# A change to a kernel

A Trainium2 kernel in Tile. Each change is traced through the code before it is run; then its result is given, and at the end why.

## The inputs

From the reference program:

~~~python
D_MODEL = 1024
BATCH = 1
SEQ = 256
DEPTH = 2
GRID_W = 64
CTX_LEN = 256
EPS = 1e-6
N_MOD = 6
N_BRANCH = 3
GLA_HEADS = 4
GLA_DK = 64
GLA_DV = 128
GLA_RANK = 16
GLA_TAU = 16.0
GLA_CHUNK = 64
GLA_SCALE = GLA_DK ** -0.5
FNET_GROUPS = 4
FNET_GROUP_W = 128
SWA_HEADS = 8
SWA_KV_HEADS = 2
SWA_HEAD_DIM = 64
SWA_GROUP = SWA_HEADS // SWA_KV_HEADS
WINDOW = 128
ROPE_BASE = 10000.0
AXIS_DIM = SWA_HEAD_DIM // 2
MOE_GROUPS = 4
MOE_EXPERTS_PER_GROUP = 4
MOE_EXPERTS = MOE_GROUPS * MOE_EXPERTS_PER_GROUP
MOE_TOPK = 2
D_EXPERT = 512
GLA_QK_W = GLA_HEADS * GLA_DK
GLA_V_W = GLA_HEADS * GLA_DV
FNET_W = FNET_GROUPS * FNET_GROUP_W
SWA_Q_W = SWA_HEADS * SWA_HEAD_DIM
SWA_KV_W = SWA_KV_HEADS * SWA_HEAD_DIM
IN_SIZES = [GLA_QK_W, GLA_V_W, SWA_KV_W, SWA_KV_W, GLA_QK_W, GLA_V_W, FNET_W, SWA_Q_W, N_BRANCH * D_MODEL]
IN_COLS = sum(IN_SIZES)
kernel_name = "hybrid_gla_fourier_swa_hmoe_dit"
_drawn_inputs = setup_inputs
def setup_inputs(seed: int = 0) -> dict:
    key = jax.random.key(seed)
    ks = jax.random.split(key, 24)
    D = D_MODEL
    def nrm(k, shape, s):
        return jax.random.normal(k, shape, jnp.float32) * s
    return {
        'x': nrm(ks[0], (BATCH, SEQ, D), 1.0),
        'c': nrm(ks[1], (BATCH, D), 1.0),
        'ctx': nrm(ks[2], (BATCH, CTX_LEN, D), 1.0),
        'c_ctx': nrm(ks[3], (D,), 1.0),
        'w_ada': nrm(ks[4], (DEPTH, D, N_MOD * D), 0.5 * D ** -0.5),
        'b_ada': nrm(ks[5], (DEPTH, N_MOD * D), 0.02),
        'g_mix': 1.0 + nrm(ks[6], (DEPTH, D), 0.05),
        'g_ffn': 1.0 + nrm(ks[7], (DEPTH, D), 0.05),
        'w_in': nrm(ks[8], (DEPTH, D, IN_COLS), D ** -0.5),
        'w_decay_down': nrm(ks[9], (DEPTH, 2, D, GLA_RANK), D ** -0.5),
        'w_decay_up': nrm(ks[10], (DEPTH, 2, GLA_RANK, GLA_QK_W), GLA_RANK ** -0.5),
        'b_decay': nrm(ks[11], (DEPTH, 2, GLA_QK_W), 0.5),
        'g_gla': 1.0 + nrm(ks[12], (DEPTH, GLA_DV), 0.05),
        'sink': nrm(ks[13], (DEPTH, SWA_HEADS), 0.5),
        'w_pa': nrm(ks[14], (DEPTH, GLA_V_W, D), GLA_V_W ** -0.5),
        'w_pb': nrm(ks[15], (DEPTH, FNET_W, D), FNET_W ** -0.5),
        'w_pc': nrm(ks[16], (DEPTH, SWA_Q_W, D), SWA_Q_W ** -0.5),
        'w_out': nrm(ks[17], (DEPTH, D, D), D ** -0.5),
        'w_router_group': nrm(ks[18], (DEPTH, D, MOE_GROUPS), D ** -0.5),
        'w_router_expert': nrm(ks[19], (DEPTH, D, MOE_EXPERTS), D ** -0.5),
        'w1': nrm(ks[20], (DEPTH, MOE_EXPERTS, D, D_EXPERT), D ** -0.5),
        'w3': nrm(ks[21], (DEPTH, MOE_EXPERTS, D, D_EXPERT), D ** -0.5),
        'w2': nrm(ks[22], (DEPTH, MOE_EXPERTS, D_EXPERT, D), D_EXPERT ** -0.5),
        'g_final': 1.0 + nrm(ks[23], (D,), 0.05),
    }
def setup_inputs(seed=0):
    import zlib
    import numpy as np
    out = dict(_drawn_inputs(seed))
    spreads = {}
    factors = {'g_gla': 5.601, 'sink': 37.416}
    for name, (base, spread) in spreads.items():
        noise = np.random.default_rng([zlib.crc32(name.encode()), seed]).standard_normal(out[name].shape)
        drawn = base * np.exp(spread * noise) if base else spread * noise
        out[name] = __import__('jax').numpy.asarray(drawn.astype(out[name].dtype))
    for name, factor in factors.items():
        out[name] = (out[name] * factor).astype(out[name].dtype)
    return out
~~~

## The kernel

This version passes the check below. Parts that the changes do not touch are left out, as marked.

~~~python
from contextlib import ExitStack
from itertools import chain
import numpy as np
import concourse.bass as bass
import concourse.tile as tile
from concourse import mybir
F32 = mybir.dt.float32
F32R = mybir.dt.float32r
BF = mybir.dt.bfloat16
I32 = mybir.dt.int32
U8 = mybir.dt.uint8
AF = mybir.ActivationFunctionType
OP = mybir.AluOpType
AX = mybir.AxisListType
PSUM = bass.MemoryType.PSUM
DRAM = bass.MemoryType.DRAM
P = 128
D = 1024
KD = 8
SEQ = 256
EPS = 1e-6
NE = 16
CAP = (128, 96)
RING = (6, 6)
ONCE = (0, 2)
AHEADG = 2
ROWS = ("0w123w", "w01w")
FE = 512
NCOL = 5888
C_KA, C_VA, C_KC, C_VC, C_QA, C_RA, C_UB, C_QC, C_G = 0, 256, 768, 896, 1024, 1280, 1792, 2304, 2816
LEVELS = [64, 32, 16, 8, 4, 2, 1, 0]
NEG = -1.0e30
BIGI = 4096.0
V_BADA, V_GMIX, V_GGLA, V_BDEC = 0, 16, 24, 25
# ... lines 35 to 84 left out
def ts(i, n):
    return slice(i * n, (i + 1) * n)
class Net:
    def __init__(self, tc, io, ctx, dbg):
        self.tc, self.io, self.ctx, self.dbg = tc, io, ctx, dbg
        self.nc = tc.nc
    def dump(self, name, ap):
        if name in self.dbg:
            self.nc.sync.dma_start(self.dbg[name], ap)
    def pool(self, stack, name, bufs=1, space=None, side=None):
        kw = {} if space is None else {"space": space}
        if space is not DRAM:
            kw["reuse_waits"] = "tile"
        if side is not None:
            kw["side"] = side
        return stack.enter_context(self.tc.tile_pool(name=name, bufs=bufs, **kw))
    def setup(self):
# ... lines 102 to 108 left out
        self.ident = kp.tile([P, P], F32, name="ident")
        nc.scalar.dma_start(self.ident, io["k_ident"])
        self.zero = kp.tile([P, P], F32, name="zero")
        nc.gpsimd.memset(self.zero, 0.0)
        self.nhalf = kp.tile([P, 16], F32, name="nhalf")
        nc.vector.memset(self.nhalf, -0.5)
        self.x = kp.tile([P, 4, D], F32, name="x")
        self.pri, self.hold, self.later, self.pre = None, [], [], None
        self.modd = [self.dr.tile([4, 2, D], F32, name=f"modd{l}") for l in range(2)]
    def setup_late(self):
        nc, io, kp = self.nc, self.io, self.kp
        def ld(name, key, shape, dt=F32):
            t = kp.tile(shape, dt, name=name)
            nc.sync.dma_start(t, io[key])
            return t
# ... lines 124 to 126 left out
        self.lmask = kp.tile([P, len(LEVELS) - 1, P], U8, name="lmask")
        self.iota = ld("iota", "k_iota", [P, P])
        self.small = ld("small", "k_small", [P, 32])
        self.sink = kp.tile([P, 2, 8], F32, name="sink")
        nc.sync.dma_start(self.sink, io["sink"].rearrange("l h -> (l h)").partition_broadcast(P)
                          .rearrange("p (l h) -> p l h", l=2))
        self.identb = kp.tile([P, P], BF, name="identb")
        nc.vector.tensor_copy(self.identb, self.ident)
        self.onesb = kp.tile([P, P], BF, name="onesb")
        nc.vector.memset(self.onesb, 1.0)
        self.trilb = kp.tile([P, P], BF, name="trilb")
        self.wmask = kp.tile([P, 2, SEQ], BF, name="wmask")
        self.iotab = kp.tile([P, P], BF, name="iotab")
# ... lines 140 to 142 left out
        tr = tp.tile([P, P], F32, name="tr")
        nc.sync.dma_start(tr, io["k_tril"])
        nc.vector.tensor_copy(self.trilb, tr)
        lm = tp.tile([P, len(LEVELS) - 1, P], F32, name="lm")
        nc.sync.dma_start(lm, io["k_lmask"])
        nc.vector.tensor_copy(self.lmask, lm)
        wm = tp.tile([P, 2, SEQ], F32, name="wm")
# ... lines 150 to 152 left out
    def psum(self, tag, bufs):
        return self.ps.tile([P, 512], F32, name=tag, tag=tag, bufs=bufs)
    def pA(self):
        return self.psum("pa", 2)
    def pF(self):
        return self.psum("pf", 1)
    def c1(self):
        return self.psum("c1", 2)
    def c2(self):
        return self.psum("c2", 2)
    def c3(self):
        return self.psum("c3", 1)
    def mm3s(self, out, ops):
        mm = self.nc.tensor.matmul
        for i, (lh, ll, rh, rl) in enumerate(ops):
            mm(out, lh, rh, start=(i == 0), stop=False)
            mm(out, lh, rl, start=False, stop=False)
        for i, (lh, ll, rh, rl) in enumerate(ops):
            mm(out, ll, rh, start=False, stop=(i == len(ops) - 1))
    def mm3(self, out, lh, ll, rh, rl, start, stop):
        mm = self.nc.tensor.matmul
        mm(out, lh, rh, start=start, stop=False)
        mm(out, lh, rl, start=False, stop=False)
        self.mm = mm(out, ll, rh, start=False, stop=stop)
    def wload(self, src, k, c, t=None):
        t = self.raw.tile([P, 2048], F32, name="wraw") if t is None else t
        v = t[:, :k * c].rearrange("p (k c) -> p k c", k=k)
        self.wd = self.nc.sync.dma_start(v, src.rearrange("(k p) c -> p k c", p=P))
        return v
    def held(self):
        so = ExitStack()
        for i in self.hold:
            so.enter_context(self.tc.issue_after(i.ins))
        return so
    def split(self, v, a, b, n=1):
        nc = self.nc
        so = self.held()
        h = self.hl.tile([P, 1024], F32R, name="whi")
        l = self.hl.tile([P, 1024], F32R, name="wlo")
# ... lines 192 to 199 left out
    def evict_hl(self, hi, lo, src):
        self.nc.scalar.activation(hi, src, AF.Copy)
        self.nc.vector.tensor_sub(lo, src, hi.bitcast(F32))
    def load_x(self):
        for t in range(4):
            src = self.io["x"] if t < 2 else self.io["ctx"]
            self.nc.sync.dma_start(self.x[:, t, :], src[0, ts(t % 2, P), :])
    def load_c(self):
# ... lines 208 to 210 left out
        cr = tp.tile([P, P], F32, name="v")
# ... lines 212 to 214 left out
        th = tp.tile([P, P], F32, name="th")
# ... lines 216 to 220 left out
        self.cT = kp.tile([P, KD, 32], F32, name="cT")
        nc.vector.memset(self.cT, 0.0)
        nc.vector.tensor_copy(self.cT[:, :, 0:2], ps[:, 0:16].rearrange("p (v k) -> p k v", v=2))
        self.sel = kp.tile([P, 2], F32, name="sel")
# ... lines 225 to 227 left out
        self.mod = [kp.tile([P, 16, 2], F32, name=f"mod{l}") for l in range(2)]
        self.gm = [kp.tile([P, KD, 2], F32, name=f"gm{l}") for l in range(2)]
    def load_vecs(self):
# ... lines 231 to 234 left out
        for l in range(2):
            v = tp.tile([P, P], F32, name="v")
            nc.vector.memset(v, 0.0)
            def row(r, ap, n):
                nc.scalar.dma_start(v[r:r + n, :], ap.rearrange("(a b) -> a b", b=P))
# ... lines 240 to 245 left out
            vt = kp.tile([P, 32], F32, name=f"vec{l}")
# ... lines 247 to 249 left out
    def ada(self, pool, l, chunks, bufs=2, alt=False):
        nc = self.nc
        w = self.io["w_ada"][l]
        for ch in chunks:
            ps = self.pA() if alt else self.pF()
            n = 4 if alt else 2
            for h in range(KD // n):
                v = pool.tile([P, n, 512], F32, name="adaw", bufs=bufs)
# ... lines 258 to 265 left out
            sb = pool.tile([P, 512], F32, name="adasb", bufs=2 if alt else 1)
# ... lines 267 to 277 left out
            br = pool.tile([2, 2, 512], F32, name="adab")
# ... lines 279 to 288 left out
    def mod_bcast(self, pool, l, kind, ns, name):
        return self.mod_rows(pool.tile([P, ns * D], F32, name=name), l, kind, ns)
    def mod_rows(self, t, l, kind, ns):
        t = t[:, :ns * D].rearrange("p (s d) -> p s d", s=ns)
        for s in range(ns):
            self.nc.sync.dma_start(t[:, s, :], self.modd[l][kind, s].partition_broadcast(P))
        return t
    def ada_gain(self, l):
        self.nc.vector.scalar_tensor_tensor(
            self.gm[l], self.mod[l][:, 8:16, :], 1.0,
            self.vec[l][:, V_GMIX:V_GMIX + 8][:, :, None].to_broadcast([P, KD, 2]),
            op0=OP.add, op1=OP.mult)
    def rsqrt_cols(self, tp, ss, n, scale, r=None):
        nc = self.nc
        r = tp.tile([P, n], F32, name="rsr", bufs=2) if r is None else r
        nc.vector.tensor_scalar(r, ss, scale, EPS, op0=OP.mult, op1=OP.add)
        self.pw = nc.gpsimd.tensor_tensor(r, r, self.nhalf[:, 0:n], op=OP.pow)
        return r
    def row_rstd(self, tp, t):
        nc = self.nc
        ss = tp.tile([P, 1], F32, name="ss", bufs=2)
        jk = tp.tile([P, D], BF, name="jk", bufs=2)
        self.sq = nc.scalar.activation(jk, self.x[:, t, :], AF.Square, accum_out=ss)
        return self.rsqrt_cols(tp, ss, 1, 1.0 / D)
    def behind(self, ins, first):
        self.tc.add_manual_dep(ins.ins, first.ins.name, mybir.DependencyInfo(
            mybir.DependencyClass.NoSync, mybir.DependencyReason.DATA), reason="issue order")
    def soon(self, t):
        if not self.pri:
            return ExitStack()
        return self.tc.high_priority(self.tc.cur_priority - self.pri[t])
    def norm_first(self):
# ... lines 321 to 324 left out
        hT = tp.tile([P, KD, 2 * SEQ], F32, name="hT")
        for s in range(2):
            xr = []
            for t in (2 * s, 2 * s + 1):
                r = self.row_rstd(tp, t)
                v = tp.tile([P, D], F32, name="xr", bufs=4)
# ... lines 331 to 366 left out
    def norm_in(self, l):
# ... lines 368 to 370 left out
        for s in range(2):
            xr = []
            for t in (2 * s, 2 * s + 1):
                with self.soon(t + 1):
                    r = self.row_rstd(tp, t)
                    v = tp.tile([P, D], F32, name="xr", bufs=4)
# ... lines 377 to 382 left out
            for k2 in range(4):
# ... lines 384 to 389 left out
                h = tp.tile([P, 2, SEQ], F32, name="hf", bufs=2)
# ... lines 391 to 399 left out
            if s == 0 and self.pri:
                for i, e in self.later:
                    self.behind(i, il if e else ih)
                self.hold.append(ih)
        st.close()
    def proj(self, whi, wlo, T, ps=None, kk=KD, rhi=None, rlo=None):
        ps = self.pA() if ps is None else ps
        rhi = self.hhi if rhi is None else rhi
        rlo = self.hlo if rlo is None else rlo
        self.mm3s(ps[:, :T], [(whi[:, k, :], wlo[:, k, :], rhi[:, k, :T], rlo[:, k, :T]) for k in range(kk)])
        return ps
    def tick(self, n):
        for _ in range(n):
            if next(self.filler, self) is self:
                break
    def win(self, l, c0, n, T, tick=0):
        src = self.io["w_in"][l]
        for i in range(0, n, 2):
            m = min(2, n - i)
            v, pre = self.pre if self.pre else (self.wload(src[:, c0 + i * P:c0 + (i + m) * P], KD, m * P), None)
            self.pre = None
            for j in range(m):
                wh, wl = pre if pre and j == 0 else self.split(v[:, :, ts(j, P)], KD, P)
                yield i + j, self.proj(wh, wl, T)
                self.tick(tick)
    def mixer(self, l, filler):
        nc, io = self.nc, self.io
        T = 2 * SEQ
# ... lines 428 to 432 left out
        self.yb = self.dr.tile([2 * TY, D], F32, name=f"yb{l}")
        def zero_rows():
            v = self.yb.rearrange("(a p) (b c) -> a p b c", p=P, c=P)
            for a in range(2 * nt):
                nc.sync.dma_start(v[a], self.zero[:, None, :].to_broadcast([P, KD, P]))
                yield
# ... lines 439 to 443 left out
        self.hhi = hp.tile([P, KD, T], F32R, name="hhi")
        self.hlo = hp.tile([P, KD, T], F32R, name="hlo")
# ... lines 446 to 464 left out
        wo = self.pool(so, "wo", side="right").tile([P, 2048], F32, name="wraw")
# ... lines 466 to 484 left out
        def half_cols(g):
            if g:
                next(g)
            for p in part:
                next(p, None)
            part[:] = [g]
        for c in range(4):
# ... lines 492 to 499 left out
            def mm_(t, i):
                for k in range(4):
                    self.mm3(ps[t // 2][:, ts(t % 2, 256)], mm[i][0][:, k, ts(t, P)], mm[i][1][:, k, ts(t, P)],
                             wp[i][0][:, k], wp[i][1][:, k], (i, k, t % 2) == (half[0], 0, 0),
                             (i, k, t % 2) == (half[1], 3, 1))
            def done(s):
                tm = op.tile([P, 2, 256], F32, name="tm", bufs=2)
                nc.vector.tensor_tensor(tm, ps[s].rearrange("p (t c) -> p t c", t=2),
                                        g1[:, s, ts(c, 256)][:, None, :].to_broadcast([P, 2, 256]), op=OP.mult)
                xs = self.x[:, 2 * s:2 * s + 2, ts(c, 256)]
                nc.vector.tensor_add(xs, xs, tm)
# ... lines 511 to 530 left out
    def open_y(self):
        self.sy, self.sm = ExitStack(), ExitStack()
        self.yp = self.pool(self.sy, "yp", bufs=2, side="right")
        self.m = self.pool(self.sm, "mp", side="right").tile([P, KD, self.TY], F32, name="m")
    def new_y(self):
        y = self.yp.tile([P, 2, 4, self.TY], F32R, name="y")
        return y[:, 0], y[:, 1]
    def merge(self, br, wp, yhi, ylo):
# ... lines 539 to 542 left out
        for j, ps in self.win(l, C_G + br * D, KD, TY, 3):
            t = sp.tile([P, 512], F32, name="gt")
# ... lines 545 to 556 left out
            else:
                u = sp.tile([P, 512], F32, name="gu")
# ... lines 559 to 567 left out
    def gla(self):
        st = ExitStack()
        nc, io, l, TY = self.nc, self.io, self.l, self.TY
        T = 2 * SEQ
        ns = TY // SEQ
        go = self.pool(st, "glao")
        ong = go.tile([P, ns * 2, 4, P], F32, name="ong")
        ssum = go.tile([P, ns * 2, 4], F32, name="ssum")
# ... lines 576 to 578 left out
        kT = gp.tile([P, 2, T], F32, name="kT")
        qT = gp.tile([P, 2, TY], F32, name="qT")
        def qproj():
            for j, ps in self.win(l, C_QA, 2, TY):
                nc.scalar.activation(qT[:, j, :], ps[:, :TY], AF.Copy, scale=0.125)
        def kproj():
            for j, ps in self.win(l, C_KA, 2, T):
                nc.scalar.activation(kT[:, j, :], ps, AF.Copy)
# ... lines 587 to 593 left out
        wdraw = dp.tile([P, KD, 2, 16], F32, name="wdraw")
        for d in range(2):
            nc.sync.dma_start(wdraw[:, :, d, :], io["w_decay_down"][l, d].rearrange("(k p) r -> p k r", p=P))
        wup = dp.tile([P, 2, 256], F32, name="wup")
# ... lines 598 to 600 left out
        wd = dp.tile([P, KD, P], F32, name="wd")
# ... lines 602 to 607 left out
        z1 = dp.tile([P, T], F32, name="z1")
        nc.scalar.activation(z1, ps, AF.Copy)
        zt, et = [], []
        for d in range(2):
            for hk in range(2):
                pz = self.c1()
                nc.tensor.matmul(pz, wup[:, d, ts(hk, P)], z1, start=True, stop=True)
                z = dp.tile([P, T], F32, name=f"z{d}{hk}")
                nc.scalar.activation(z, pz, AF.Identity,
                                     bias=self.vec[l][:, V_BDEC + 2 * d + hk:V_BDEC + 2 * d + hk + 1])
                e = dp.tile([P, T], F32, name=f"e{d}{hk}")
# ... lines 619 to 625 left out
        for d in range(2):
            for hk in range(2):
                i = 2 * d + hk
                nc.vector.scalar_tensor_tensor(zt[i], zt[i], 0.0, et[i], op0=OP.min, op1=OP.subtract)
                c = gp.tile([P, T], F32, name=f"cum{d}{hk}")
# ... lines 631 to 645 left out
        vt = gp.tile([P, 4, 512], F32, name="vt")
        S = {}
        for d in range(2):
            for hk in range(2):
                S[d, hk] = gp.tile([P, 256], F32, name=f"S{d}{hk}")
        se = ExitStack()
        gq = self.pool(se, "glav")
        for j, ps in self.win(l, C_VA, 4, T):
            vT = gq.tile([P, T], F32, name="vT", bufs=2)
# ... lines 655 to 659 left out
        for d in range(2):
            for hk in range(2):
                c = cum[d, hk]
                last = c[:, T - 1:T] if d == 0 else c[:, SEQ:SEQ + 1]
                kh = gq.tile([P, SEQ], F32, name="kh", bufs=2)
# ... lines 665 to 670 left out
                kht = gq.tile([P, 2, P], F32, name="kht", bufs=2)
# ... lines 672 to 682 left out
        for i in range(2):
            z = gs.tile([P, 2, TY], F32, name=f"Qz{i}")
# ... lines 685 to 688 left out
        def put_q(E, hk):
            nonlocal nq
            z = Qz[nq % 2]
            nq += 1
            for h in range(2):
                r = ts(h, 64)
                if E is None:
                    nc.gpsimd.tensor_scalar(z[r, h, :], qT[r, hk, :], 2.0, 0.0, op0=OP.mult, op1=OP.add)
                else:
                    nc.vector.tensor_mul(z[r, h, :E.shape[-1]], qT[r, hk, :E.shape[-1]], E[r])
            return z
        for hk in range(2):
            A = gs.tile([P, ns, 2, 2, SEQ], F32, name="A")
            cf, cb = cum[0, hk], cum[1, hk]
            for li, m in enumerate([128] + LEVELS):
                if m:
                    nb = TY // (2 * m)
                    DE = gs.tile([P, 2, TY], F32, name="DE", bufs=2)
# ... lines 707 to 719 left out
                    Kt = gs.tile([P, TY], F32, name="Kt", bufs=2)
# ... lines 721 to 746 left out
            for d in range(2):
                E = gs.tile([P, SEQ], F32, name="Ei", bufs=2)
                nc.scalar.activation(E, cum[d, hk][:, 0:SEQ], AF.Exp, scale=1.0 / 16)
                qs.append(put_q(E, hk))
            for t in range(2 * ns):
# ... lines 752 to 766 left out
                for h in range(2):
                    sq = gs.tile([P, P], F32, name="osq", bufs=2)
# ... lines 769 to 776 left out
        for h, ps in self.win(l, C_RA, 4, TY, 3):
            th = go.tile([P, TY], F32, name="rth")
            nc.scalar.activation(th, ps[:, :TY], AF.Tanh, scale=0.5)
            s_ = go.tile([P, TY], F32, name=f"sr{h}")
# ... lines 781 to 787 left out
        hg = gf.tile([P, 1], F32, name="hgg")
        nc.vector.tensor_scalar(hg, self.vec[l][:, V_GGLA:V_GGLA + 1], 0.5, None, op0=OP.mult)
        for h in range(4):
# ... lines 791 to 793 left out
            y = gf.tile([P, TY], F32, name="ya", bufs=2)
# ... lines 795 to 798 left out
    def swa(self, st):
        nc, io, l, TY = self.nc, self.io, self.l, self.TY
        T = 2 * SEQ
        sp = self.pool(st, "swa")
        cos, sin = self.cs[:, 0], self.cs[:, 1]
        qq = sp.tile([P, 4, TY], F32, name="qq")
        kz = [[sp.tile([P, T], F32, name=f"kz{g}{h}") for h in range(2)] for g in range(2)]
        vc = sp.tile([P, 4, P], F32, name="vc")
# ... lines 807 to 811 left out
        def rope(src, dst):
            pr = self.c1()
            nc.tensor.matmul(pr[:, :SEQ], self.rot, src[:, :SEQ], start=True, stop=True)
            a = tp.tile([P, SEQ], F32, name="ra", bufs=2)
            nc.gpsimd.tensor_mul(a, src[:, :SEQ], cos)
            b = tp.tile([P, SEQ], F32, name="rb", bufs=2)
            nc.vector.tensor_mul(b, pr[:, :SEQ], sin)
            nc.vector.tensor_add(dst, a, b)
# ... lines 820 to 822 left out
        kc = tp.tile([P, T], F32, name="kc")
# ... lines 824 to 833 left out
        vT = tp.tile([P, T], F32, name="vcT")
# ... lines 835 to 844 left out
        for i in range(4):
            g = i // 2
            for s in range(TY // SEQ):
                nk = 4 if s == 0 else 2
                pT = []
                for hh in range(2):
                    h = 2 * i + hh
                    kk = kz[g][hh]
                    PT = sp.tile([P, nk, SEQ], F32, name="PT", bufs=3, tag="PT")
                    for qt in range(2):
# ... lines 855 to 862 left out
                        mx = sp.tile([P, 4], F32, name="mx", bufs=3)
# ... lines 864 to 867 left out
                        pe = sp.tile([P, 512], F32, name="pe", bufs=3)
                        sm = sp.tile([P, 4], F32, name="sm", bufs=3)
# ... lines 870 to 888 left out
    def fourier(self, st):
# ... lines 890 to 894 left out
        d0 = tp.tile([P, 256], F32, name="d0")
        nc.sync.dma_start(d0, io["k_dch"])
        ch, cl = fp.tile([P, 256], F32R, name="chh"), fp.tile([P, 256], F32R, name="chl")
        self.evict_hl(ch, cl, d0)
        d1 = tp.tile([P, 2, 2, SEQ], F32, name="d1")
        nc.sync.dma_start(d1, io["k_dseq"])
        sh, sl = fp.tile([P, 2, 2, SEQ], F32R, name="sh"), fp.tile([P, 2, 2, SEQ], F32R, name="sl")
# ... lines 902 to 904 left out
        for g, ps in self.win(l, C_UB, 4, TY, 2):
            uh, ul = fp.tile([P, TY], F32R, name="uh", bufs=2), fp.tile([P, TY], F32R, name="ul", bufs=2)
            self.evict_hl(uh, ul, ps[:, :TY])
            Wh = fp.tile([P, nt, 2, P], F32R, name="Wh", bufs=2)
            Wl = fp.tile([P, nt, 2, P], F32R, name="Wl", bufs=2)
# ... lines 910 to 925 left out
    def router_w(self, pool, l):
        nc, io = self.nc, self.io
        ns = 2 - l
        wr = pool.tile([P, KD, 20], F32, name="wr")
        nc.sync.dma_start(wr[:, :, 0:4], io["w_router_group"][l].rearrange("(k p) g -> p k g", p=P))
        nc.sync.dma_start(wr[:, :, 4:20], io["w_router_expert"][l].rearrange("(k p) g -> p k g", p=P))
        gs = pool.tile([P, 2, 2, KD], F32, name="gs2")
# ... lines 933 to 935 left out
        self.wrg.append(self.kp.tile([P, ns, KD, 20], F32, name=f"wrg{l}"))
        self.bv.append(self.kp.tile([P, ns, 20], F32, name=f"bv{l}"))
        for s in range(ns):
# ... lines 939 to 941 left out
            for k in range(KD):
                sb = pool.tile([P, P], F32, name="sb")
# ... lines 944 to 948 left out
    def moe_pre(self, l, T, ww):
# ... lines 950 to 952 left out
        self.h2b = self.dr.tile([T, D], F32, name=f"h2b{l}")
        self.rings = [self.pool(self.sd, "ra", bufs=RING[l])] * RING[l] + [self.raw] * 2
        self.once = [self.pool(self.sd, "rc", bufs=ONCE[l])] * ONCE[l] if ONCE[l] else []
        if self.once:
            ww.append(self.wload(self.io["w_out"][l][:, ts(3, 256)], KD, 256, self.once[0].tile([P, 2048], F32, name="wraw")))
        self.hp = hp = self.pool(self.sh, "moeh", side="right")
        self.xtr = [hp.tile([P, 2, 2, P], F32, name=f"xtr{i}") for i in range(3)]
        self.g2 = self.mod_bcast(hp, l, 2, ns, "gm2")
        self.h2 = hp.tile([P, nt, D], F32, name="h2")
        self.s2 = self.mod_bcast(hp, l, 1, ns, "sh2")
        self.ssq = hp.tile([P, ns, 2, 4], F32, name="ssq")
        gen = self.pieces_of(l)
        self.pieces = chain([next(gen) for _ in range(RING[l])], gen)
    def ring(self):
        t = self.rings.pop(0)
        self.rings.append(t)
        return t.tile([P, 2048], F32, name="wraw")
    def pieces_of(self, l):
        def up(w, e, c):
            return self.wload(self.io[w][l, e, ts(c, 512), :], 4, 512, self.ring()), 2
        def down(e, c):
            return self.wload(self.io["w2"][l, e, ts(c, 256), :], 2, 1024, self.ring()), 1
        yield up("w1", 0, 0)
        for e in range(NE):
            yield up("w1", e, 1)
            yield up("w3", e, 0)
            yield up("w3", e, 1)
            if e + 1 < NE:
                yield up("w1", e + 1, 0)
            yield down(e, 0)
            yield down(e, 1)
    def splits_of(self):
        n = 5
        for v, a in self.pieces:
            for u in range(2):
                yield self.split(v[:, ts(u, a), :], a, 1024 // a, 4 if n > 3 else 1)
            n = max(1, n - 1)
    def moe_cols(self, c, s):
# ... lines 991 to 999 left out
        for t in range(2):
            jk = hp.tile([P, 256], BF, name="jk", bufs=2)
# ... lines 1002 to 1011 left out
    def moe_rows(self):
# ... lines 1013 to 1015 left out
        lg = self.lg = dp.tile([P, nt, 20], F32, name="lg")
        rr = hp.tile([P, ns, 2], F32, name="rr")
        lv = lg.rearrange("p (s t) c -> p s t c", s=ns)
        pv = self.pl[:, :nt * 20].rearrange("p (s t c) -> p s t c", s=ns, t=2)
        for s in range(ns):
            ss = hp.tile([P, 2], F32, name="ss", bufs=2)
            nc.vector.reduce_sum(ss, self.ssq[:, s], axis=AX.X)
            self.rsqrt_cols(hp, ss, 2, 1.0 / D, rr[:, s])
            for t in range(2):
                h, r = self.h2[:, 2 * s + t], rr[:, s, t:t + 1]
                with ExitStack() if s + t == 0 and ns == 2 else self.tc.issue_after(self.xe.ins):
                    nc.scalar.activation(h, h, AF.Copy, scale=r)
        nc.vector.tensor_tensor(lv, pv, rr[:, :, :, None].to_broadcast([P, ns, 2, 20]), op=OP.mult)
        nc.vector.tensor_tensor(lv, lv, self.bv[self.l][:, :, None, :].to_broadcast([P, ns, 2, 20]), op=OP.add)
        def shift(eng, t, c0, c1):
            h = self.h2[:, t, c0:c1]
            return eng.tensor_add(h, h, self.s2[:, t // 2, c0:c1])
        def rows(t):
            self.hw[t] = nc.sync.dma_start(self.h2b[ts(t, P), :], self.h2[:, t])
        self.hw = {}
        for t in range(nt):
            with ExitStack() if t == 0 and ns == 2 else self.tc.issue_after(self.pw.ins):
                shift(nc.gpsimd, t, 0, D if t < nt - 1 else D // 2)
            if t == nt - 1:
                self.rest = shift(nc.vector, t, D // 2, D)
            rows(t)
    def moe_ahead(self, l):
        n = 2 - l
        y1 = self.pool(self.sd, "rb1", bufs=n, side="right")
        y0 = self.pool(self.sd, "rb0", bufs=n, side="right")
        self.spare = y1
        self.rings[2:2] = self.once[1:] + [y0] * n + [y1] * (n - 1) + self.once[:1]
        gen = self.pieces
        first = [next(gen) for _ in range(len(self.rings) - ROWS[l].count("w"))]
        last = self.wd
        for o in ROWS[l]:
            if o == "w":
                with self.tc.issue_after(last.ins):
                    first.append(next(gen))
                last = self.wd
            else:
                self.behind(self.hw[int(o)], last)
                last = self.hw[int(o)]
        self.pieces = chain(first, gen)
        gen = self.splits_of()
        self.wsp = chain([next(gen) for _ in range(2)], gen)
    def moe(self, l):
        nc, io, tc = self.nc, self.io, self.tc
        T = 2 * SEQ if l == 0 else SEQ
        nt = T // P
        ns, cap = T // SEQ, CAP[l]
        dp, h2b, yb, lg = self.dp, self.h2b, self.yb, self.lg
        gund = self.dr.tile([NE, P, nt], F32, name=f"gund{l}")
        def tl(shape, name, dt=F32):
            return dp.tile(shape, dt, name=name)
        V = nc.vector
        w4 = self.small[:, 0:4][:, None, :].to_broadcast([P, nt, 4])
        w44 = self.small[:, 0:4][:, None, None, :].to_broadcast([P, nt, 4, 4])
        def first_max(src, w, sh, name):
            m = tl(sh, name + "m")
            V.reduce_max(m, src, axis=AX.X)
            eq = tl(sh + [4], name + "e")
            m_ = m[(slice(None),) * len(sh) + (None,)].to_broadcast(sh + [4])
            V.tensor_tensor(eq, src, m_, op=OP.is_ge)
            V.tensor_tensor(eq, eq, w, op=OP.mult)
            mw = tl(sh, name + "w")
            V.reduce_max(mw, eq, axis=AX.X)
            V.tensor_tensor(eq, eq, mw[(slice(None),) * len(sh) + (None,)].to_broadcast(sh + [4]), op=OP.is_equal)
            return m, eq
        self.dump(f"lg{l}", lg)
        le = lg[:, :, 4:20].rearrange("p t (g j) -> p t g j", g=4)
        m1, oh1 = first_max(le, w44, [P, nt, 4], "a")
        gmx, ohg = first_max(lg[:, :, 0:4], w4, [P, nt], "g")
        V.scalar_tensor_tensor(le, oh1, -3.0e38, le, op0=OP.mult, op1=OP.add)
        m2, oh2 = first_max(le, w44, [P, nt, 4], "b")
        O = tl([P, 2, nt, NE], "O")
        for r, oh in ((0, oh1), (1, oh2)):
            V.tensor_tensor(O[:, r].rearrange("p t (g j) -> p t g j", g=4), oh,
                            ohg[:, :, :, None].to_broadcast([P, nt, 4, 4]), op=OP.mult)
        Mf = tl([P, nt, NE], "Mf")
        V.tensor_add(Mf, O[:, 0], O[:, 1])
        Mb = tl([P, nt, NE], "Mb", BF)
        self.behind(self.rest, V.tensor_copy(Mb, Mf))
        pc = self.c2()
        for t in range(nt):
            for u in range(t + 1):
                nc.tensor.matmul(pc[:, ts(t, NE)], self.trilb if u == t else self.onesb, Mb[:, u, :],
                                 start=(u == 0), stop=(u == t))
        for u in range(nt):
            nc.tensor.matmul(pc[:, ts(nt, NE)], self.onesb, Mb[:, u, :], start=(u == 0), stop=(u == nt - 1))
        pm = tl([P, nt, NE], "pm")
        pcv = pc[:, :nt * NE].rearrange("p (t e) -> p t e", t=nt)
        V.scalar_tensor_tensor(pm, pcv, 1.0, Mf, op0=OP.add, op1=OP.mult)
        vals = tl([P, nt, NE, 3], "vals", BF)
        V.tensor_copy(vals[:, :, :, 2], O[:, 1])
        nc.gpsimd.tensor_copy(vals[:, :, :, 0], self.small[:, 4:5][:, :, None].to_broadcast([P, nt, NE]))
        for t in range(nt):
            nc.gpsimd.memset(vals[:, t, :, 1], float(t) - BIGI / P)
        sp = ExitStack()
        mp = self.pool(sp, "moem")
        sr = ExitStack()
        mr = self.pool(sr, "moea", side="right")
        pe = [mr.tile([P, nt, P], BF, name=f"pe{i}") for i in range(4)]
        xgs = []
        for i in range(AHEADG + 1):
            xg = mr.tile([P, D], F32, name=f"xg{i}")
            nc.gpsimd.memset(xg, 0.0)
            xgs.append(xg)
        tkf = tl([P, NE], "tkf")
        tki = tl([P, NE], "tki", I32)
        yki = tl([P, NE], "yki", I32)
        gsl = tl([P, NE], "gsl")
        gv = tl([P, nt, NE, 3], "gv", BF)
        def slots(a, b):
            n = b - a
            pv = self.pF()
            for i in range(n):
                for t in range(nt):
                    V.tensor_scalar(pe[i][:, t, :], self.iotab, pm[:, t, a + i:a + i + 1], None, op0=OP.is_equal)
                for t in range(nt):
                    nc.tensor.matmul(pv[:, ts(i, 3)], pe[i][:, t, :], vals[:, t, a + i, :],
                                     start=(t == 0), stop=(t == nt - 1))
            sv = mp.tile([P, 4, 3], F32, name="sv")
            sv = sv[:, :n]
            V.tensor_copy(sv, pv[:, :3 * n].rearrange("p (e c) -> p e c", c=3))
            tk = tkf[:, a:b]
            V.scalar_tensor_tensor(tk, sv[:, :, 1], float(P), sv[:, :, 0], op0=OP.mult, op1=OP.add)
            V.tensor_scalar(tki[:, a:b], tk, BIGI, None, op0=OP.add)
            V.tensor_scalar(tk, tk, BIGI, None, op0=OP.add)
            self.last = V.scalar_tensor_tensor(yki[:, a:b], sv[:, :, 2], float(T), tk, op0=OP.mult, op1=OP.add)
            return a, b
        def slot_gates(a, b):
            pv = self.pF()
            for i in range(b - a):
                for t in range(nt):
                    nc.tensor.matmul(pv[:, ts(i, 3)], pe[i][:, t, :], gv[:, t, a + i, :],
                                     start=(t == 0), stop=(t == nt - 1))
            V.reduce_sum(gsl[:, a:b], pv[:, :3 * (b - a)].rearrange("p (e c) -> p e c", c=3), axis=AX.X)
        def gather(e):
            return nc.gpsimd.indirect_dma_start(out=xgs[e % len(xgs)][:cap], out_offset=None, in_=h2b,
                                         in_offset=bass.IndirectOffsetOnAxis(ap=tki[:cap, e:e + 1], axis=0),
                                         bounds_check=T - 1, oob_is_err=False)
        def scatter(ye, e):
            return nc.gpsimd.indirect_dma_start(out=yb, out_offset=bass.IndirectOffsetOnAxis(ap=yki[:cap, e:e + 1], axis=0),
                                         in_=ye[:cap], in_offset=None, bounds_check=2 * T - 1, oob_is_err=False)
        first = slots(0, 1)
        gather(0)
        so = ExitStack()
        so.enter_context(tc.issue_after(self.last.ins))
        cnt = tl([P, 1], "cnt")
        V.reduce_max(cnt, pc[:, ts(nt, NE)], axis=AX.X)
        cnti = tl([P, 1], "cnti", I32)
        V.tensor_copy(cnti, cnt)
        gd = tl([P, nt, 4], "gd")
        V.tensor_tensor(gd, lg[:, :, 0:4], gmx[:, :, None].to_broadcast([P, nt, 4]), op=OP.subtract)
        nc.scalar.activation(gd, gd, AF.Exp)
        gg = tl([P, nt], "gg")
        V.reduce_sum(gg, gd, axis=AX.X)
        V.reciprocal(gg, gg)
        ed = tl([P, nt], "ed")
        V.tensor_sub(m2, m2, m1)
        V.tensor_tensor(m2, m2, ohg, op=OP.mult)
        V.reduce_sum(ed, m2, axis=AX.X)
        nc.scalar.activation(ed, ed, AF.Exp)
        G = tl([P, 2, nt], "G")
        p1 = tl([P, nt], "p1")
        V.tensor_scalar(p1, ed, 1.0, None, op0=OP.add)
        V.reciprocal(p1, p1)
        V.tensor_mul(G[:, 0], p1, gg)
        V.tensor_mul(G[:, 1], ed, G[:, 0])
        V.tensor_tensor(O, O, G[:, :, :, None].to_broadcast([P, 2, nt, NE]), op=OP.mult)
        Gt = tl([P, nt, NE], "Gt")
        V.tensor_add(Gt, O[:, 0], O[:, 1])
        gun = tl([P, NE, nt], "gun")
        V.scalar_tensor_tensor(gun.rearrange("p e t -> p t e"), pcv, float(CAP[l]), Gt, op0=OP.is_ge, op1=OP.mult)
        V.tensor_copy(gv[:, :, :, 0], Gt)
        V.tensor_sub(Gt, Gt, gv[:, :, :, 0])
        V.tensor_copy(gv[:, :, :, 1], Gt)
        V.tensor_sub(Gt, Gt, gv[:, :, :, 1])
        V.tensor_copy(gv[:, :, :, 2], Gt)
        wsp = [next(self.wsp) for _ in range(3)]
        self.wsp = chain(wsp, self.wsp)
        so.close()
        slot_gates(*first)
        slot_gates(*slots(1, 4))
        def tokens(e):
            xg = xgs[e % len(xgs)]
            xh = mp.tile([P, KD, P], F32R, name="xh", bufs=2)
            xl = mp.tile([P, KD, P], F32R, name="xl", bufs=2)
            for c in range(2):
                pt = self.c1()
                for k in range(4):
                    nc.tensor.transpose(pt[:, ts(k, P)], xg[:, ts(4 * c + k, P)], self.ident)
                self.evict_hl(xh[:, ts(c, 4)].rearrange("p a b -> p (a b)"),
                              xl[:, ts(c, 4)].rearrange("p a b -> p (a b)"), pt)
            return xh, xl
        def up(ps, xx, c):
            for u in range(2):
                wh, wl = next(self.wsp)
                for k in range(2):
                    kk = 4 * c + 2 * u + k
                    self.mm3(ps, xx[0][:, kk, :], xx[1][:, kk, :], wh[:, k, :], wl[:, k, :], kk == 0, kk == KD - 1)
        for e in range(1, AHEADG + 1):
            gather(e)
        xx = tokens(0)
        p1 = self.pA()
        up(p1, xx, 0)
        for e in range(NE):
            up(p1, xx, 1)
            xn = tokens(e + 1) if e + 1 < NE else None
            if e + 1 + AHEADG < NE:
                g = gather(e + 1 + AHEADG)
            if e:
                self.behind(scatter(*put), g)
            p3 = self.pA()
            for c in range(2):
                up(p3, xx, c)
            th = mp.tile([P, FE], F32, name="th", bufs=2)
            nc.scalar.activation(th, p1, AF.Tanh, scale=0.5)
            V.scalar_tensor_tensor(th, th, 1.0, p1, op0=OP.add, op1=OP.mult)
            V.tensor_mul(th, th, p3)
            pt = self.c3()
            for k in range(4):
                nc.tensor.transpose(pt[:, ts(k, P)], th[:, ts(k, P)], self.ident)
            hh = mp.tile([P, 4, P], F32R, name="hh", bufs=2)
            hl = mp.tile([P, 4, P], F32R, name="hl_", bufs=2)
            self.evict_hl(hh.rearrange("p a b -> p (a b)"), hl.rearrange("p a b -> p (a b)"), pt)
            xx = xn
            if e == NE - 2:
                sr.close()
                rp = self.pool(sr, "rows", side="right")
                gb = self.mod_bcast(rp, l, 3, ns, "gb")
            if e + 1 < NE:
                p1 = self.pA()
                up(p1, xx, 0)
            if e in (0, 3, 7):
                slot_gates(*slots((e + 1) // 4 * 4 + 4, (e + 1) // 4 * 4 + 8))
            p2 = [self.c2(), self.c2()]
            for k in range(4):
                wh, wl = next(self.wsp)
                for o in range(2):
                    self.mm3(p2[o], hh[:, k, :], hl[:, k, :], wh[:, 0, ts(o, 512)], wl[:, 0, ts(o, 512)],
                             k == 0, k == 3)
            ye = self.spare.tile([P, 2048], F32, name="wraw") if e == NE - 1 else mp.tile([P, D], F32, name="ye", bufs=3)
            for o in range(2):
                nc.scalar.activation(ye[:, ts(o, 512)], p2[o], AF.Copy, scale=gsl[:, e:e + 1])
            if e < NE - 1:
                put = (ye, e)
                continue
            oh = ye[:, D:D + T]
            for t in range(nt):
                V.tensor_scalar(oh[:, ts(t, P)], self.iota, float(P * t), tkf[:, e:e + 1],
                                op0=OP.add, op1=OP.is_equal)
        sp.close()
        def rows(t):
            yr = (self.ring() if t < 3 else rp.tile([P, 2048], F32, name="row3")).rearrange("p (r d) -> p r d", r=2)
            nc.sync.dma_start(yr, yb.rearrange("(r q) d -> q r d", r=2)[ts(t, P)])
            return yr
        yrs = [rows(t) for t in range(nt)]
        n = nc.values_load(cnti[0:1, 0:1], min_val=0, max_val=T)
        with tc.If(n > CAP[l]):
            self.moe_general(l, T, h2b, gun, gund, gb)
        self.pri = []
        for t in range(nt):
            self.pri.append(tc.cur_priority)
            yr = yrs[t]
            pt = [self.c1(), self.c2()]
            for o in range(2):
                nc.tensor.matmul(pt[o], oh[:, ts(t, P)], ye[:, ts(o, 512)], start=True, stop=True)
            i = [(nc.gpsimd.tensor_add(yr[:, 0], yr[:, 0], yr[:, 1]), False)]
            for o in range(2):
                i.append((V.tensor_add(yr[:, 1, ts(o, 512)], pt[o], yr[:, 0, ts(o, 512)]), True))
            self.later += i if t >= 2 else []
            V.tensor_mul(yr[:, 1], yr[:, 1], gb[:, t // 2])
            V.tensor_add(self.x[:, t], self.x[:, t], yr[:, 1])
        self.pri.append(tc.cur_priority)
        sr.close()
        self.sd.close()
        self.dump(f"x2{l}", self.x[:, :nt])
    def moe_general(self, l, T, h2b, gun, gund, g2):
        nc, io, tc = self.nc, self.io, self.tc
        nt = T // P
        nc.sync.dma_start(gund.rearrange("e p t -> p e t"), gun)
        for s in range(T // SEQ):
            with tc.tile_pool(name="gen", bufs=1) as gp:
                h2T = gp.tile([P, KD, SEQ], F32, name="gh2T")
                for t in range(2):
                    hr = gp.tile([P, D], F32, name="ghr")
                    nc.sync.dma_start(hr, h2b[ts(2 * s + t, P), :])
                    for k in range(KD):
                        pt = self.c1()
                        nc.tensor.transpose(pt[:, 0:P], hr[:, ts(k, P)], self.ident)
                        nc.vector.tensor_copy(h2T[:, k, ts(t, P)], pt[:, 0:P])
                with tc.For_i(0, NE, 1) as e:
                    gs = gp.tile([P, nt], F32, name="gs")
                    nc.sync.dma_start(gs, gund[bass.ds(e, 1)].rearrange("e p t -> p (e t)"))
                    hid = gp.tile([P, 4, SEQ], F32, name="hid")
                    for f in range(4):
                        ph = []
                        for w in ("w1", "w3"):
                            wt = gp.tile([P, KD, P], F32, name="wt")
                            nc.sync.dma_start(wt, io[w][l][bass.ds(e, 1), :, ts(f, P)]
                                              .rearrange("e (k p) c -> p (e k) c", p=P))
                            ps = self.pA()
                            for k in range(KD):
                                nc.tensor.matmul(ps[:, :SEQ], wt[:, k, :], h2T[:, k, :], start=(k == 0),
                                                 stop=(k == KD - 1))
                            ph.append(ps)
                        nc.scalar.activation(hid[:, f, :], ph[0][:, :SEQ], AF.Tanh, scale=0.5)
                        nc.vector.scalar_tensor_tensor(hid[:, f, :], hid[:, f, :], 1.0, ph[0][:, :SEQ],
                                                       op0=OP.add, op1=OP.mult)
                        nc.vector.tensor_mul(hid[:, f, :], hid[:, f, :], ph[1][:, :SEQ])
                    for c in range(4):
                        wt = gp.tile([P, 4, 256], F32, name="wt")
                        nc.sync.dma_start(wt, io["w2"][l][bass.ds(e, 1), :, ts(c, 256)]
                                          .rearrange("e (k p) c -> p (e k) c", p=P))
                        for t in range(2):
                            ps = self.pA()
                            for f in range(4):
                                nc.tensor.matmul(ps[:, :256], hid[:, f, ts(t, P)], wt[:, f, :],
                                                 start=(f == 0), stop=(f == 3))
                            yt = gp.tile([P, 256], F32, name="yt")
                            nc.vector.scalar_tensor_tensor(yt, ps[:, :256], gs[:, 2 * s + t:2 * s + t + 1],
                                                           g2[:, s, ts(c, 256)], op0=OP.mult, op1=OP.mult)
                            xs = self.x[:, 2 * s + t, ts(c, 256)]
                            nc.vector.tensor_add(xs, xs, yt)
    def finish(self, out):
        nc = self.nc
        st = ExitStack()
        tp = self.pool(st, "fin")
        gf = tp.tile([P, D], F32, name="gf")
        nc.sync.dma_start(gf, self.io["g_final"].partition_broadcast(P))
        for t in range(2):
            with self.soon(t + 1):
                r = self.row_rstd(tp, t)
                o = tp.tile([P, D], F32, name="o", bufs=2)
                nc.vector.scalar_tensor_tensor(o, self.x[:, t, :], r, gf, op0=OP.mult, op1=OP.mult)
                nc.sync.dma_start(out[0, ts(t, P), :], o)
        st.close()
def body(tc, io, out, dbg=None, upto=99):
    with ExitStack() as ctx:
        n = Net(tc, io, ctx, dbg or {})
        n.setup()
        n.load_c()
        def filler(pool):
            yield from n.ada(pool, 0, range(4, 12))
            yield from n.router_w(pool, 0)
            yield from n.ada(pool, 1, range(12))
            n.ada_gain(1)
            yield from n.router_w(pool, 1)
        n.mixer(0, filler)
        if upto < 2:
            return
        n.moe(0)
        if upto < 3:
            return
        n.mixer(1, None)
        if upto < 4:
            return
        n.moe(1)
        n.finish(out)
_INS = ["x", "c", "ctx", "c_ctx", "w_ada", "b_ada", "g_mix", "g_ffn", "w_in", "w_decay_down", "w_decay_up",
        "b_decay", "g_gla", "sink", "w_pa", "w_pb", "w_pc", "w_out", "w_router_group", "w_router_expert",
        "w1", "w3", "w2", "g_final"]
def kernel(**inputs):
    import concourse.bacc as bacc
    from concourse.bass_utils import run_bass_kernel_spmd
    nc = bacc.Bacc("TRN2", target_bir_lowering=False, num_devices=1)
    arrays, io = {}, {}
    host = {name: np.ascontiguousarray(inputs[name]) for name in _INS}
    host.update(consts())
    for name, a in host.items():
        key = f"in_{name}_dram"
        arrays[key] = a
        io[name] = nc.dram_tensor(key, a.shape, mybir.dt.from_np(a.dtype), kind="ExternalInput").ap()
    out = nc.dram_tensor("out_0_dram", (1, SEQ, D), F32, kind="ExternalOutput").ap()
    with tile.TileContext(nc) as tc:
        body(tc, io, out)
    r = run_bass_kernel_spmd(nc, [arrays], core_ids=[0])
    return r.results[0]["out_0_dram"]
~~~

## The check

Each version is built for the chip and then run in the instruction-level simulator with its race detector on. The run must end, and the outputs must be finite and agree with the reference within bounds. A version can fail by a data race, a semaphore race, a deadlock, NaN or inf, wrong values, a read of memory that it has not written, or a refusal by the build. The simulator fills memory that was never written with NaN and refuses most reads of bytes that still belong to an earlier tile. Tile gives a tile its slot at its first write; tiles of one tag take their slots in the order in which the code first writes them, while other ready work may be reordered; a deadlock over slots is found when the kernel is built. The race detector takes semaphore waits and drains, with what follows from them, as order. Queue order serves between TensorE's matmuls and transposes, except in the row-tile case below; on another engine it does not order a compute instruction's write after an earlier compute instruction's read, whatever the distance. It also counts as data races, when nothing orders them, two engines on one PSUM bank and 32-partition quadrant, reads included; two matmuls from different row tiles of one tiling mode into one bank and quadrant; and two Pool instructions in which different Q7 cores both read or both write the same 16 partitions, the cores being counted from each operand's start partition. A wait on an engine's compute instruction covers its earlier compute instructions. Most reads of SBUF or PSUM bytes last written under another tensor's name are refused, padding included.

## Change 1, to the kernel above

~~~diff
--- before.py
+++ after.py
@@ -1218,13 +1218,14 @@
         for e in range(1, AHEADG + 1):
             gather(e)
         xx = tokens(0)
+        gather(AHEADG + 1)
         p1 = self.pA()
         up(p1, xx, 0)
         for e in range(NE):
             up(p1, xx, 1)
             xn = tokens(e + 1) if e + 1 < NE else None
-            if e + 1 + AHEADG < NE:
-                g = gather(e + 1 + AHEADG)
+            if e + 2 + AHEADG < NE:
+                g = gather(e + 2 + AHEADG)
             if e:
                 self.behind(scatter(*put), g)
             p3 = self.pA()
~~~

### Trace

1. The diff hunk by hunk.
 - Added line `gather(AHEADG + 1)`, that is `gather(3)`, after `xx = tokens(0)`. It touches `xgs[0]`, reads column 3 of `tki`, and reads `h2b`.
 - In the loop, `gather(e + 1 + AHEADG)` under `e + 1 + AHEADG < NE` becomes `gather(e + 2 + AHEADG)` under `e + 2 + AHEADG < NE`. It touches `xgs[(e+4) % 3]` and column e+4 of `tki`. The handle `g`, used by `self.behind(scatter(*put), g)`, changes with it. No pool, shape, tag or PSUM bank changes.

2. Buffer reuse. `xgs` has `AHEADG + 1` = 3 tiles. Can a gather overwrite rows still to be transposed?
 - Before the loop, `gather(0)`, `gather(1)`, `gather(2)` fill 0, 1, 2. `tokens(0)` reads `xgs[0]`, then `gather(3)` writes `xgs[0]`: the read is earlier in the code.
 - e=0: `tokens(1)` reads `xgs[1]`, then `gather(4)` writes `xgs[1]`.
 - e=6: `tokens(7)` reads `xgs[1]`, then `gather(10)` writes `xgs[1]`.
 - e=11: `tokens(12)` reads `xgs[0]`, then `gather(15)` writes `xgs[0]`; it is read by `tokens(15)` at e=14.
 - Each gather follows the last reader of its buffer, and expert e+4's data is not needed before `tokens(e + 4)`. Tile derives the wait for the write after read from the recorded accesses. The buffers hold up; what is lost is only some slack.

3. Coverage of experts. Before: 0, 1, 2, 3; loop e=0..11 gives 4..15. At e=12, 12+4 = 16 is not below 16, so no gather. All sixteen are gathered once.

4. The handle `g`. At e=0 it is set by `gather(4)`, and `if e:` first uses it at e=1, after `gather(5)`. From e=12 to e=15 `g` stays the handle of `gather(15)`, issued at e=11. Each scatter is placed behind an instruction already traced on the same queue, so no cycle comes from it. `sr.close()` at e=14 comes after `gather(15)` and `tokens(15)`.

5. The index operand. `gather(e)` reads `ap=tki[:cap, e:e + 1]`. Who writes each column of `tki` before its gather? The only writer is `V.tensor_scalar(tki[:, a:b], tk, BIGI, None, op0=OP.add)` in `slots(a, b)`.
 - `first = slots(0, 1)` writes column 0, and `gather(0)` follows.
 - `slot_gates(*slots(1, 4))` writes columns 1, 2, 3. So `gather(1)`, `gather(2)` and the added `gather(3)` read written columns.
 - e=0: `gather(4)` reads column 4. The next writer is `if e in (0, 3, 7): slot_gates(*slots((e + 1) // 4 * 4 + 4, ...))`, which for e=0 is `slots(4, 8)`. That line stands after the gather, `up(p3, xx, c)`, the transposes of `th` and `up(p1, xx, 0)` in the same trip.
 - In the version before, e=0 issued `gather(3)` and `gather(4)` came at e=1, after `slots(4, 8)`. The one-trip move crosses that writer.

6. Is there another writer of column 4, such as a memset? `tki = tl([P, NE], "tki", I32)` only names the tile; `tl` is `dp.tile(...)`. No printed line clears it. Tile orders instructions from the accesses seen so far in code order, so a later `slots(4, 8)` becomes a write that waits for this read, never a producer for it. Column 4 of all `cap` = 128 rows is therefore read unwritten on every schedule.

7. The other batch boundaries. e=3: `gather(7)` uses column 7, written at e=0, and `slots(8, 12)` follows. e=4: `gather(8)`, already written. e=7: `gather(11)` is in columns 8..11; `slots(12, 16)` follows; e=8: `gather(12)` is written. Only expert 4 is hit, in each layer.

8. What the read meets. The bytes lie in a tile whose slot was taken at the write of column 0, and these bytes of it hold fill or an earlier tile's data. `bounds_check=T - 1, oob_is_err=False` would skip out-of-range indices, leaving `xgs[1]` with expert 1's tokens, so wrong values would come later. The offending read itself comes first, in layer 0, before any output.

9. Weighing. The buffers, counts and scatter order hold. The certain fault is `gather(4)` at e=0 reading `tki[:cap, 4:5]` ahead of `slots(4, 8)`. The forecast is a read of memory not written; wrong values are the fallback if the index read were tolerated.

Verdict before the run: it reads memory that it has not written, or goes out of bounds (chance of passing: 3 in 100).

### Result

The version read memory that it had not written, or went out of bounds.

~~~text
RuntimeError: Attempt to read data for sbuf tensor tki_5388 (id: 761) accessed memory that's potentially conflicting with
  - adaw_4359 (line 257, 
~~~

## Trying a fix

Step 5 found it: `tki_5388` (id 761) is the index tile, read at column 4 by `gather(4)` before `slots(4, 8)`. As step 8 allowed, its bytes are an earlier tile's: `adaw_4359`, line 257; there the message is cut. That batch must precede the loop.

~~~diff
--- before.py
+++ after.py
@@ -1220,4 +1220,5 @@
         xx = tokens(0)
         gather(AHEADG + 1)
+        slot_gates(*slots(4, 8))
         p1 = self.pA()
         up(p1, xx, 0)
@@ -1250,5 +1251,5 @@
                 p1 = self.pA()
                 up(p1, xx, 0)
-            if e in (0, 3, 7):
+            if e in (3, 7):
                 slot_gates(*slots((e + 1) // 4 * 4 + 4, (e + 1) // 4 * 4 + 8))
             p2 = [self.c2(), self.c2()]
~~~

Columns 4 to 7 are now written before the loop, so `gather(4)` has a producer. Trips 3 and 7 still write 8 to 11 and 12 to 15 before `gather(8)` and `gather(12)`. The moved batch reuses `pe`, `sv` and the single `pf` bank earlier, after `slot_gates` of experts 1 to 3, and adds no tile. A changed schedule could still expose a slot deadlock or race, but the same dependencies suggest a pass. Chance of passing: 88 in 100.

The patched version passed the check.

The run confirms that the check passes with columns 4 to 7 written before the loop; the patched version was not run on a chip. The patch cures the fault and keeps gathers 3 to 15 where the change put them; gathers 0 to 2 never moved. It gives up the place of `slots(4, 8)` behind expert 0's `up` calls. "That batch must precede the loop" is too strong: it has to precede `gather(4)`, so in trip 0 the gather could instead follow the batch.

## Why change 1 failed

The rule is in the check: most reads of bytes that still belong to an earlier tile are refused, and this index read is one of them. Tile orders conflicting accesses to the same bytes as the code states them, so a write that stands after a read can only follow it. Before the change, `gather(4)` came at e=1, one trip after `slots(4, 8)`.

The fault would harm the result on a chip too (not run): leftover bits would serve as row indices, and with `oob_is_err=False` expert 4 would most likely get wrong rows or keep those of expert 1 in `xgs[1]`.

The trace in hindsight. The forecast was right, and steps 5 and 6 decided it. Step 8 left open whether the bytes held fill or an earlier tile's data; the message settles it as the latter. Its wrong-values fallback was never reached. Step 6 spoke only of printed lines; `tki` is made and filled in printed code. Step 7's finding that only expert 4 is hit agrees with the patched version, which passed with the batches at e=3 and e=7 left where they were.

To carry over. When a read such as an indirect gather is moved earlier, check for each trip that the writer of every operand it reads, here the batch call filling its index column, stands before it in the code, not just that the data buffer is free.
